# Accumulation helper for the seven-product block matmul in the feed-forward up projection

A Trainium2 kernel in Tile, reviewed for correctness before it was run.

## The reference

~~~python
import math
import jax, jax.numpy as jnp
from jax import lax
import numpy as np
D_MODEL = 1024
BATCH = 1
SEQ = 1024
DEPTH = 2
DEC_BATCH = 1
DEC_SEQ = 32
PAST_LEN = 512
CHUNK = 64
N_EVEN = (DEPTH + 1) // 2
N_ODD = DEPTH // 2
PLE_DIM = 256
D_FF = -(-8 * D_MODEL // (3 * 256)) * 256
DEEPNORM_ALPHA = (2 * DEPTH) ** 0.25
DEEPNORM_BETA = (8 * DEPTH) ** -0.25
POOL_WIDTH = D_MODEL // 2
POOL_WINDOWS = (2, 4, 8, 16)
POOL_GROUP = POOL_WIDTH // len(POOL_WINDOWS)
POOL_HIST = max(POOL_WINDOWS) - 1
CONV_WIDTH = D_MODEL // 2
CONV_K = 3
EVEN_PROJ = POOL_WIDTH + 3 * CONV_WIDTH
SGU_WIDTH = D_MODEL // 2
SGU_BLOCK = 128
SGU_GROUPS = 4
SGU_GDIM = SGU_WIDTH // SGU_GROUPS
SSM_INNER = D_MODEL // 2
SSM_HEADDIM = 64
SSM_HEADS = SSM_INNER // SSM_HEADDIM
SSM_GROUPS = 2
SSM_STATE = 128
SSM_CONV_K = 4
SSM_XBC = SSM_INNER + 2 * SSM_GROUPS * SSM_STATE
ODD_PROJ = 2 * SGU_WIDTH + SSM_INNER + SSM_XBC + SSM_HEADS
MIX_WIDTH = D_MODEL
kernel_name = 'hybrid_pool_conv_sgu_ssd_stream_step'
def layer_norm(x, g, b, eps=1e-5):
    xf = x.astype(jnp.float32)
    mu = jnp.mean(xf, -1, keepdims=True)
    var = jnp.mean(jnp.square(xf - mu), -1, keepdims=True)
    return ((xf - mu) * lax.rsqrt(var + eps) * g + b).astype(x.dtype)
def causal_dw_conv(hist, x, w):
    K, L = w.shape[0], x.shape[1]
    xp = jnp.concatenate([hist.astype(x.dtype), x], axis=1)
    y = w[0] * xp[:, 0:L]
    for k in range(1, K):
        y = y + w[k] * xp[:, k:k + L]
    return y, xp[:, L:]
def pool_mixer(hist, u, pos0, w_grp, scale):
    b, L, c = u.shape
    up = jnp.concatenate([hist.astype(u.dtype), u], axis=1)
    cs = jnp.pad(jnp.cumsum(up.astype(jnp.float32), axis=1), ((0, 0), (1, 0), (0, 0)))
    pos = pos0 + jnp.arange(L)
    uf = u.astype(jnp.float32)
    outs = []
    for gi, win in enumerate(POOL_WINDOWS):
        sl = slice(gi * POOL_GROUP, (gi + 1) * POOL_GROUP)
        end = cs[:, POOL_HIST + 1:POOL_HIST + 1 + L, sl]
        start = cs[:, POOL_HIST + 1 - win:POOL_HIST + 1 - win + L, sl]
        cnt = jnp.minimum(win, pos + 1).astype(jnp.float32)[None, :, None]
        outs.append((end - start) / cnt - uf[..., sl])
    d = jnp.stack(outs, axis=2)
    y = jnp.einsum('blgc,gcd->blgd', d, w_grp.astype(jnp.float32)).reshape(b, L, c) * scale
    return y.astype(u.dtype), up[:, L:]
def short_conv_mixer(hist, b_gate, c_gate, h, w_conv):
    cv, new_hist = causal_dw_conv(hist, c_gate * h, w_conv)
    return b_gate * cv, new_hist
def sgu_mixer(u, v, w_s, b_s, ln_g, ln_b):
    v = layer_norm(v, ln_g, ln_b)
    b, L, _ = u.shape
    blk = min(SGU_BLOCK, L)
    nb = L // blk
    mask = jnp.tril(jnp.ones((blk, blk), bool))
    ws = jnp.where(mask, w_s[:, :blk, :blk], 0.0)
    vb = v.reshape(b, nb, blk, SGU_GROUPS, SGU_GDIM)
    mixed = jnp.einsum('gts,bnsgd->bntgd', ws, vb) + b_s[:, :blk].T[None, None, :, :, None]
    return u * mixed.reshape(b, L, SGU_WIDTH), v
def ssd_scan(x, dt, a, bm, cm, h0):
    f32 = jnp.float32
    b, L, H, P = x.shape
    G, N = bm.shape[2], bm.shape[3]
    R = H // G
    Q = min(CHUNK, L)
    nc = L // Q
    xc = x.astype(f32).reshape(b, nc, Q, G, R, P)
    dtc = dt.astype(f32).reshape(b, nc, Q, G, R)
    bc = bm.astype(f32).reshape(b, nc, Q, G, N)
    cc = cm.astype(f32).reshape(b, nc, Q, G, N)
    acum = jnp.cumsum(dtc * a.reshape(G, R), axis=2)
    causal = jnp.tril(jnp.ones((Q, Q), bool))[:, :, None, None]
    seg = acum[:, :, :, None] - acum[:, :, None, :]
    decay = jnp.exp(jnp.where(causal, seg, -jnp.inf))
    cb = jnp.einsum('bctgn,bcsgn->bctsg', cc, bc)
    m = cb[..., None] * decay * dtc[:, :, None]
    y = jnp.einsum('bctsgr,bcsgrp->bctgrp', m, xc)
    to_end = jnp.exp(acum[:, :, -1:] - acum) * dtc
    s_blk = jnp.einsum('bcsgn,bcsgrp->bcgrpn', bc, xc * to_end[..., None])
    blk_decay = jnp.exp(acum[:, :, -1])
    def step(h, inp):
        s, dcy = inp
        return h * dcy[..., None, None] + s, h
    h_last, h_in = lax.scan(step, h0.astype(f32).reshape(b, G, R, P, N),
                            (jnp.moveaxis(s_blk, 1, 0), jnp.moveaxis(blk_decay, 1, 0)))
    h_in = jnp.moveaxis(h_in, 0, 1)
    y = y + jnp.einsum('bctgn,bcgrpn->bctgrp', cc, h_in) * jnp.exp(acum)[..., None]
    return y.reshape(b, L, H, P), h_last.reshape(b, H, P, N)
def gated_rmsnorm(y, z, w, eps=1e-5):
    g = y * jax.nn.silu(z.astype(jnp.float32))
    gs = g.reshape(*g.shape[:-1], SSM_GROUPS, SSM_INNER // SSM_GROUPS)
    gs = gs * lax.rsqrt(jnp.mean(jnp.square(gs), -1, keepdims=True) + eps)
    return gs.reshape(g.shape) * w
def mamba2_mixer(hist, h0, z, xbc, dt_raw, conv_w, conv_b, dt_bias, a_log, d_skip, norm_w):
    b, L, _ = z.shape
    xc, new_hist = causal_dw_conv(hist, xbc, conv_w)
    xc = jax.nn.silu(xc + conv_b)
    gn = SSM_GROUPS * SSM_STATE
    xs = xc[..., :SSM_INNER].reshape(b, L, SSM_HEADS, SSM_HEADDIM)
    bm = xc[..., SSM_INNER:SSM_INNER + gn].reshape(b, L, SSM_GROUPS, SSM_STATE)
    cm = xc[..., SSM_INNER + gn:].reshape(b, L, SSM_GROUPS, SSM_STATE)
    dt = jax.nn.softplus(dt_raw.astype(jnp.float32) + dt_bias.astype(jnp.float32))
    a = -jnp.exp(a_log.astype(jnp.float32))
    y, h_last = ssd_scan(xs, dt, a, bm, cm, h0)
    y = y + d_skip.astype(jnp.float32)[:, None] * xs.astype(jnp.float32)
    y = gated_rmsnorm(y.reshape(b, L, SSM_INNER), z, norm_w)
    return y.astype(z.dtype), new_hist, h_last.astype(h0.dtype)
def swiglu(x, w1, w3, w2):
    return (jax.nn.silu(x @ w1) * (x @ w3)) @ w2
def trunk(x, ple, pos0, st_pool, st_conv, st_ssm_conv, st_ssm, w):
    new_pool, new_conv, new_v, new_ssm_conv, new_ssm = [], [], [], [], []
    for i in range(DEPTH):
        j = i // 2
        if i % 2 == 0:
            hcat = x @ w['w_in_even'][j]
            a_in = hcat[..., :POOL_WIDTH]
            b_gate = hcat[..., POOL_WIDTH:POOL_WIDTH + CONV_WIDTH]
            c_gate = hcat[..., POOL_WIDTH + CONV_WIDTH:POOL_WIDTH + 2 * CONV_WIDTH]
            h_in = hcat[..., POOL_WIDTH + 2 * CONV_WIDTH:]
            ya, hp = pool_mixer(st_pool[j], a_in, pos0, w['pool_mix_w'][j], w['pool_scale'][j])
            yb, hc = short_conv_mixer(st_conv[j], b_gate, c_gate, h_in, w['conv_w'][j])
            mix = jnp.concatenate([ya, yb], -1) @ w['w_out_even'][j]
            new_pool.append(hp)
            new_conv.append(hc)
        else:
            hcat = x @ w['w_in_odd'][j]
            o1 = 2 * SGU_WIDTH
            o2 = o1 + SSM_INNER
            o3 = o2 + SSM_XBC
            u = jax.nn.gelu(hcat[..., :SGU_WIDTH])
            v = jax.nn.gelu(hcat[..., SGU_WIDTH:o1])
            yc, v_n = sgu_mixer(u, v, w['sgu_w'][j], w['sgu_b'][j], w['sgu_ln_g'][j], w['sgu_ln_b'][j])
            yd, hc, hs = mamba2_mixer(st_ssm_conv[j], st_ssm[j], hcat[..., o1:o2], hcat[..., o2:o3],
                                      hcat[..., o3:], w['ssm_conv_w'][j], w['ssm_conv_b'][j],
                                      w['ssm_dt_bias'][j], w['ssm_a_log'][j], w['ssm_d'][j],
                                      w['ssm_norm_w'][j])
            mix = jnp.concatenate([yc, yd], -1) @ w['w_out_odd'][j]
            new_v.append(v_n)
            new_ssm_conv.append(hc)
            new_ssm.append(hs)
        x = layer_norm(DEEPNORM_ALPHA * x + mix, w['ln1_g'][i], w['ln1_b'][i])
        x = layer_norm(DEEPNORM_ALPHA * x + swiglu(x, w['w_ff1'][i], w['w_ff3'][i], w['w_ff2'][i]),
                       w['ln2_g'][i], w['ln2_b'][i])
        x = x + (ple[i] @ w['w_ple'][i]) * jax.nn.sigmoid(x @ w['w_ple_gate'][i])
    return (x, jnp.stack(new_pool), jnp.stack(new_conv), jnp.stack(new_v),
            jnp.stack(new_ssm_conv), jnp.stack(new_ssm))
def setup_inputs(seed: int = 0) -> dict:
    key = jax.random.key(seed)
    ks = iter(jax.random.split(key, 64))
    f32 = jnp.float32
    NE, NO = N_EVEN, N_ODD
    def nrm(shape, scale):
        return jax.random.normal(next(ks), shape, f32) * scale
    def gain(shape):
        return 1.0 + nrm(shape, 0.02)
    dt0 = jnp.exp(jax.random.uniform(next(ks), (NO, SSM_HEADS), f32, math.log(1e-3), math.log(1e-1)))
    a0 = jax.random.uniform(next(ks), (NO, SSM_HEADS), f32, 1.0, 16.0)
    return {
        'x_prompt': nrm((BATCH, SEQ, D_MODEL), 1.0),
        'x_sample': nrm((DEC_BATCH, DEC_SEQ, D_MODEL), 1.0),
        'p_prompt': nrm((DEPTH, BATCH, SEQ, PLE_DIM), 1.0),
        'p_sample': nrm((DEPTH, DEC_BATCH, DEC_SEQ, PLE_DIM), 1.0),
        'state_pool': nrm((NE, DEC_BATCH, POOL_HIST, POOL_WIDTH), 1.0),
        'state_conv': nrm((NE, DEC_BATCH, CONV_K - 1, CONV_WIDTH), 1.0),
        'state_ssm_conv': nrm((NO, DEC_BATCH, SSM_CONV_K - 1, SSM_XBC), 1.0),
        'state_ssm': nrm((NO, DEC_BATCH, SSM_HEADS, SSM_HEADDIM, SSM_STATE), 0.5),
        'w_in_even': nrm((NE, D_MODEL, EVEN_PROJ), D_MODEL ** -0.5),
        'pool_mix_w': nrm((NE, len(POOL_WINDOWS), POOL_GROUP, POOL_GROUP), POOL_GROUP ** -0.5),
        'pool_scale': 1.0 + nrm((NE, POOL_WIDTH), 0.1),
        'conv_w': nrm((NE, CONV_K, CONV_WIDTH), CONV_K ** -0.5),
        'w_out_even': nrm((NE, MIX_WIDTH, D_MODEL), MIX_WIDTH ** -0.5 * DEEPNORM_BETA),
        'w_in_odd': nrm((NO, D_MODEL, ODD_PROJ), D_MODEL ** -0.5),
        'sgu_w': nrm((NO, SGU_GROUPS, SGU_BLOCK, SGU_BLOCK), SGU_BLOCK ** -0.5),
        'sgu_b': gain((NO, SGU_GROUPS, SGU_BLOCK)),
        'sgu_ln_g': gain((NO, SGU_WIDTH)),
        'sgu_ln_b': nrm((NO, SGU_WIDTH), 0.02),
        'ssm_conv_w': nrm((NO, SSM_CONV_K, SSM_XBC), SSM_CONV_K ** -0.5),
        'ssm_conv_b': nrm((NO, SSM_XBC), 0.02),
        'ssm_dt_bias': dt0 + jnp.log(-jnp.expm1(-dt0)),
        'ssm_a_log': jnp.log(a0),
        'ssm_d': gain((NO, SSM_HEADS)),
        'ssm_norm_w': gain((NO, SSM_INNER)),
        'w_out_odd': nrm((NO, MIX_WIDTH, D_MODEL), MIX_WIDTH ** -0.5 * DEEPNORM_BETA),
        'ln1_g': gain((DEPTH, D_MODEL)),
        'ln1_b': nrm((DEPTH, D_MODEL), 0.02),
        'ln2_g': gain((DEPTH, D_MODEL)),
        'ln2_b': nrm((DEPTH, D_MODEL), 0.02),
        'w_ff1': nrm((DEPTH, D_MODEL, D_FF), D_MODEL ** -0.5),
        'w_ff3': nrm((DEPTH, D_MODEL, D_FF), D_MODEL ** -0.5),
        'w_ff2': nrm((DEPTH, D_FF, D_MODEL), D_FF ** -0.5 * DEEPNORM_BETA),
        'w_ple': nrm((DEPTH, PLE_DIM, D_MODEL), PLE_DIM ** -0.5),
        'w_ple_gate': nrm((DEPTH, D_MODEL, D_MODEL), D_MODEL ** -0.5),
    }
def reference(x_prompt, x_sample, p_prompt, p_sample, state_pool, state_conv, state_ssm_conv, state_ssm,
              w_in_even, pool_mix_w, pool_scale, conv_w, w_out_even,
              w_in_odd, sgu_w, sgu_b, sgu_ln_g, sgu_ln_b, ssm_conv_w, ssm_conv_b, ssm_dt_bias,
              ssm_a_log, ssm_d, ssm_norm_w, w_out_odd,
              ln1_g, ln1_b, ln2_g, ln2_b, w_ff1, w_ff3, w_ff2, w_ple, w_ple_gate):
    w = {
        'w_in_even': w_in_even, 'pool_mix_w': pool_mix_w, 'pool_scale': pool_scale,
        'conv_w': conv_w, 'w_out_even': w_out_even,
        'w_in_odd': w_in_odd, 'sgu_w': sgu_w, 'sgu_b': sgu_b, 'sgu_ln_g': sgu_ln_g, 'sgu_ln_b': sgu_ln_b,
        'ssm_conv_w': ssm_conv_w, 'ssm_conv_b': ssm_conv_b, 'ssm_dt_bias': ssm_dt_bias,
        'ssm_a_log': ssm_a_log, 'ssm_d': ssm_d, 'ssm_norm_w': ssm_norm_w, 'w_out_odd': w_out_odd,
        'ln1_g': ln1_g, 'ln1_b': ln1_b, 'ln2_g': ln2_g, 'ln2_b': ln2_b,
        'w_ff1': w_ff1, 'w_ff3': w_ff3, 'w_ff2': w_ff2, 'w_ple': w_ple, 'w_ple_gate': w_ple_gate,
    }
    bp = x_prompt.shape[0]
    dtp = x_prompt.dtype
    z_pool = jnp.zeros((N_EVEN, bp, POOL_HIST, POOL_WIDTH), dtp)
    z_conv = jnp.zeros((N_EVEN, bp, CONV_K - 1, CONV_WIDTH), dtp)
    z_ssm_conv = jnp.zeros((N_ODD, bp, SSM_CONV_K - 1, SSM_XBC), dtp)
    z_ssm = jnp.zeros((N_ODD, bp, SSM_HEADS, SSM_HEADDIM, SSM_STATE), state_ssm.dtype)
    y_prompt, pool_p, conv_p, _, ssm_conv_p, ssm_p = trunk(
        x_prompt, p_prompt, 0, z_pool, z_conv, z_ssm_conv, z_ssm, w)
    y_sample, pool_s, conv_s, sgu_v_s, ssm_conv_s, ssm_s = trunk(
        x_sample, p_sample, PAST_LEN, state_pool, state_conv, state_ssm_conv, state_ssm, w)
    return (y_prompt, y_sample, pool_p, pool_s, conv_p, conv_s, sgu_v_s, ssm_conv_p, ssm_conv_s, ssm_p, ssm_s)
_first_inputs = setup_inputs
def setup_inputs(seed=0):
    import zlib
    import numpy as np
    out = dict(_first_inputs(seed))
    spreads = {}
    factors = {}
    for name, (base, spread) in spreads.items():
        noise = np.random.default_rng([zlib.crc32(name.encode()), seed]).standard_normal(out[name].shape)
        drawn = base * np.exp(spread * noise) if base else spread * noise
        out[name] = __import__('jax').numpy.asarray(drawn.astype(out[name].dtype))
    for name, factor in factors.items():
        out[name] = (out[name] * factor).astype(out[name].dtype)
    return out
_narrow_inputs = setup_inputs
def setup_inputs(seed=0):
    out = dict(_narrow_inputs(seed))
    wider = {'sgu_b': 12.0, 'sgu_ln_g': 3.37, 'sgu_ln_b': 3.35, 'ssm_d': 12.0, 'ssm_norm_w': 12.0}
    for name, times in wider.items():
        mean = out[name].mean()
        out[name] = (mean + times * (out[name] - mean)).astype(out[name].dtype)
    return out
_drawn_inputs = setup_inputs
def setup_inputs(seed=0):
    import zlib
    import numpy as np
    out = dict(_drawn_inputs(seed))
    spreads = {}
    factors = {}
    for name, (base, spread) in spreads.items():
        noise = np.random.default_rng([zlib.crc32(name.encode()), seed]).standard_normal(out[name].shape)
        drawn = base * np.exp(spread * noise) if base else spread * noise
        out[name] = __import__('jax').numpy.asarray(drawn.astype(out[name].dtype))
    for name, factor in factors.items():
        out[name] = (out[name] * factor).astype(out[name].dtype)
    return out
~~~

## The kernel before

This version read memory that it had not written, or went out of bounds:

~~~text
RuntimeError: Attempt to read data for sbuf tensor s0_1_3010 (id: 173) accessed memory that's potentially conflicting with
  - yf1_135 (line 262, 
~~~

Parts that the change does not touch are left out, as marked.

~~~python
from contextlib import ExitStack
import numpy as np
import concourse.bass as bass
from concourse import mybir
F32 = mybir.dt.float32
F32R = mybir.dt.float32r
AF = mybir.ActivationFunctionType
ALU = mybir.AluOpType
PSUM = bass.MemoryType.PSUM
DRAM = bass.MemoryType.DRAM
P = 128
SEQ, DEC = 1024, 32
T = SEQ + DEC
D = 1024
KD = D // P
DFF = 2816
NF = DFF // P
NG = NF // 2
ALPHA = 4.0**0.25
EPS = 1e-5
CH = [(0, 384), (384, 384), (768, 288)]
TH = T // 2
WINDOWS = (2, 4, 8, 16)
DV = 520
UNIT = 2 * DV
LN_A, LN_B, LN_C, LN_D, LN_S = 4.0, 5.0, 2.0, 4.0, 1.0
SSD_US, SGU_US = 6.0, 6.0
WARM = 4
# ... lines 29 to 36 left out
class Weights:
    AHEAD = 4
# ... lines 39 to 41 left out
    def place(self):
        self.count += 1
        self.rest = None
        return self.pool.tile([P, 2, T], F32R, tag="w", name=f"w{self.count}", bufs=4)
# ... lines 46 to 52 left out
    def raw(self, src):
        self.count += 1
        raw = self.pool.tile([P, T], F32, tag="raw", name=f"raw{self.count}", bufs=2)[:, :src.shape[1]]
        self.nc.sync.dma_start(out=raw, in_=src)
        return raw
    def temp(self, n):
        self.count += 1
        return self.temps.tile([P, TH], F32, tag="bf", name=f"bf{self.count}", bufs=5)[:, :n]
# ... lines 61 to 69 left out
    def _make(self, order):
        for kind, key, src in order:
            if kind == "steps":
                yield from src()
            elif kind == "unit":
                raw = self.raw(src)
                yield key, 2, self.split(self.place()[:, :, :src.shape[1]], raw)
            elif kind == "22":
                yield key, 1, self.split(self.half(), self.raw(src[1][:, 512:1024]))
            else:
                r0, r1 = (self.raw(v) for v in src)
                a11, a12, a21, a22 = (r[:, h * 512:(h + 1) * 512] for r in (r0, r1) for h in range(2))
                own = lambda x: (key, 1, self.split(self.half(), x))
# ... lines 83 to 151 left out
class Kernel:
# ... lines 153 to 174 left out
    def bank(self, tag="mm"):
        self.nbank = getattr(self, "nbank", 0) + 1
        return self.psum.tile([P, 512], F32, tag=tag, name=f"{tag}{self.nbank}", bufs=self.psum_bufs[tag])
# ... lines 178 to 187 left out
    def build(self):
        nc, tc, a = self.nc, self.tc, self.a
        with ExitStack() as ctx:
            const = ctx.enter_context(tc.tile_pool(name="const", bufs=1))
            dram = ctx.enter_context(tc.tile_pool(name="dram", bufs=1, space=DRAM))
            ring = ctx.enter_context(tc.tile_pool(name="ring", bufs=1, side="right"))
# ... lines 194 to 196 left out
            self.stream = const.tile([P, KD, T], F32, name="stream")
# ... lines 198 to 205 left out
            cst = const.tile([P, 3 * P + 64], F32, name="cst")
# ... lines 207 to 209 left out
            prm = const.tile([P, 124], F32, name="prm")
# ... lines 211 to 217 left out
            self.mhalf = const.tile([P, 8], F32, name="mhalf")
            nc.vector.memset(self.mhalf, -0.5)
            self.rD = const.tile([P, 1], F32, name="rD")
# ... lines 221 to 224 left out
            self.spill = dram.tile([P, KD, T], F32, name="spill")
            self.acd = dram.tile([72, P], F32, name="acd")
            self.hidden = [dram.tile([P, 2, 2, NG, TH], F32, name=f"hidden{i}") for i in range(2)]
            for layer in range(2):
                (self.layer1_mixer if layer else self.layer0_mixer)(self.x)
                with ExitStack() as stack:
                    self.hp = stack.enter_context(tc.tile_pool(name=f"h{layer}", bufs=1, reuse_waits="tile"))
                    self.w.temps = self.hp
                    self.tail(layer)
                    self.tp = stack.enter_context(tc.tile_pool(name=f"t{layer}", bufs=1, reuse_waits="tile"))
                    self.psum = stack.enter_context(
                        tc.tile_pool(name=f"psb{layer}", bufs=1, space=PSUM, reuse_waits="tile")
# ... lines 237 to 241 left out
    def operand(self, name, dtype=F32R):
        self.xh, self.xl = (self.const.tile([P, KD, T], dtype, tag=f"x{q}", name=f"x{q}{name}", bufs=1) for q in "hl")
        self.x = [[x[:, :, t0:t0 + n] for x in (self.xh, self.xl)] for t0, n in CH]
    def split(self, x, ks, src):
        nc = self.nc
        nc.scalar.activation(x[0][:, ks, :], src, AF.Copy)
        nc.vector.tensor_tensor(x[1][:, ks, :], src, x[0][:, ks, :].bitcast(F32), op=ALU.subtract)
    def layer0_mixer(self, x):
        nc, tc, a = self.nc, self.tc, self.a
        W = 15 + SEQ + 15 + DEC
        with ExitStack() as ctx:
            mp = ctx.enter_context(tc.tile_pool(name="mix0", bufs=1, reuse_waits="tile"))
            self.psum = ctx.enter_context(
                tc.tile_pool(name="ps0", bufs=1, space=PSUM, reuse_waits="tile")
            )
            self.psum_bufs = {"mm": 6, "ms": 2}
            wg = mp.tile([P, 4, P], F32, name="wg")
            nc.sync.dma_start(out=wg, in_=a["pmix"])
            pool_out = mp.tile([P, 4, 30], F32, name="pool_out")
            conv_out = mp.tile([P, 4, 4], F32, name="conv_out")
            yf = [mp.tile([P, KD, CH[c][1]], F32, tag=f"yf{c}", name=f"yf{c}") for c in range(3)]
# ... lines 263 to 268 left out
            for g0 in (0, 2):
                units = self.w.get(("w_in0", g0), ("w_in0", g0 + 1))
                us = []
                for i in range(2):
                    u = mp.tile([P, W], F32, tag="u", name=f"u{g0 + i}", bufs=2)
# ... lines 274 to 284 left out
                for i, u in enumerate(us):
                    g = g0 + i
                    s, step = u, 1
                    while step < WINDOWS[g]:
                        s2 = mp.tile([P, W], F32, tag="s", name=f"s{g}_{step}", bufs=2)
# ... lines 290 to 293 left out
                    d = mp.tile([P, T], F32, tag="d", name=f"d{g}", bufs=2)
# ... lines 295 to 310 left out
            for i in range(4):
                units = self.w.get(*[("w_in0", 4 + 3 * i + j) for j in range(3)])
                chp = mp.tile([P, 4 + T], F32, tag="chp", name=f"chp{i}", bufs=2)
                nc.vector.memset(chp[:, 0:2], 0.0)
                nc.sync.dma_start(out=chp[:, 2 + SEQ:4 + SEQ], in_=a["hconv"][:, i, :])
                for c, (t0, n) in enumerate(CH):
                    pc, ph, pb = (self.feature_mm(w, x, c, sel=self.in_sel) for w in units)
                    cs = mp.tile([P, 384], F32, tag="cs", name=f"cs{i}_{c}", bufs=2)
# ... lines 319 to 323 left out
                    cv = mp.tile([P, 384], F32, tag="cv", name=f"cv{i}_{c}", bufs=2)
# ... lines 325 to 339 left out
    def layer1_mixer(self, x):
        nc, tc, a = self.nc, self.tc, self.a
        W = 3 + SEQ + 3 + DEC
        with ExitStack() as ctx:
            mp = ctx.enter_context(tc.tile_pool(name="mix1", bufs=1, reuse_waits="tile"))
            self.psum = ctx.enter_context(
                tc.tile_pool(name="ps1", bufs=1, space=PSUM, reuse_waits="tile")
# ... lines 347 to 349 left out
            row = mp.tile([P, 1560], F32, name="row")
# ... lines 351 to 354 left out
            self.ws = mp.tile([P, 4, P], F32, name="ws")
# ... lines 356 to 360 left out
            cout = mp.tile([P, KD, 6], F32, name="cout")
            self.eal = mp.tile([P, 8], F32, name="eal")
            nc.scalar.activation(self.eal, alog, AF.Exp)
            post = self.acc
            cp = tc.tile_pool(name="conv1", bufs=1, reuse_waits="tile")
            cpool = cp.__enter__()
            ws, pres = {}, {}
            for m, c in [(0, 0), (1, 0), (0, 1), (0, 2), (1, 1), (1, 2)] + [(m, c) for m in range(2, 8) for c in range(3)]:
                if c == 0:
                    (ws[m],) = self.w.get(("w_xbc", m))
                    pres[m] = cpool.tile([P, W], F32, tag="pre", name=f"pre{m}", bufs=2)
# ... lines 372 to 383 left out
                cv = cpool.tile([P, 384], F32, tag="scv", name=f"scv{m}_{c}", bufs=2)
# ... lines 385 to 403 left out
            self.sp = ctx.enter_context(tc.tile_pool(name="scan1", bufs=1, reuse_waits="tile"))
            self.u = [mp.tile([P, 4, CH[c][1]], F32, tag=f"u1{c}", name=f"u1{c}") for c in range(3)]
            self.ys = [mp.tile([P, 512], F32, tag=f"ys{tt}", name=f"ys{tt}") for tt in range(9)]
            self.xb = mp.tile([P, 72], F32, name="xb")
            nc.vector.memset(self.xb, 0.0)
            for (tt, c0), ps in self.token_mm("w_dv", x, DV, [(0, 264), (264, 256)]):
                _, _, L = tok_loc(tt)
                if c0 == 0:
                    v = self.sp.tile([P, 512], F32, tag="tmp", name=f"v{tt}", bufs=3)
# ... lines 413 to 421 left out
            for m in range(4):
                (w,) = self.w.get(("w_u", m))
                for c, (t0, n) in enumerate(CH):
                    ps = self.feature_mm(w, x, c, sel=self.in_sel)
                    g = self.sp.tile([P, 512], F32, tag="tmp", name=f"gu{m}_{c}", bufs=3)
# ... lines 427 to 431 left out
            for (tt, _), ps in self.token_mm("w_z", x, 512, [(0, 512)]):
                c, off, L = tok_loc(tt)
                z = self.sp.tile([P, 512], F32, tag="tmp", name=f"z{tt}", bufs=3)
# ... lines 435 to 462 left out
    def token_mm(self, name, x, width, parts):
# ... lines 464 to 466 left out
        def some(job, ps, ks):
# ... lines 468 to 477 left out
            self.passed(3 * len(ks) * cols)
        at = 0
        while at < len(jobs):
            n = 3 if at in (0, len(jobs) - 3) else 1
            split = 6 if at == 0 else 4 if n == 3 else KD
            banks = [self.bank() for _ in range(n)]
            for ks in (range(split), range(split, KD))[:1 + (n > 1)]:
                if at == 0 and ks.start:
                    units += self.w.get((name, 3))
                for job, ps in zip(jobs[at:at + n], banks):
                    some(job, ps, ks)
                    if ks.stop == KD:
                        yield job[:2], ps
            at += n
    def softplus(self):
        nc, mp = self.nc, self.mp
        n = 72
        def t(name):
            return mp.tile([P, n], F32, tag=name, name=name)
# ... lines 497 to 516 left out
    def decays(self):
# ... lines 518 to 521 left out
        self.acum, self.ea = (mp.tile([P, 72], F32, tag=name, name=name) for name in ("acum", "ea"))
# ... lines 523 to 528 left out
        rows = mp.tile([72, P], F32, name="acrows")
# ... lines 530 to 532 left out
    def ssd(self, tt):
# ... lines 534 to 538 left out
        def t(shape, tag, bufs=1):
            return self.sp.tile([P, *shape], F32, tag=tag, name=f"{tag}_{tt}", bufs=bufs)
        eb = t([8, P], "eb", 2)
        E = eb[:, :, :L]
# ... lines 543 to 545 left out
        E = E[:L]
# ... lines 547 to 581 left out
    def ssd_out(self, tt, eb, xdt, xend, xD, bt, dcy):
# ... lines 583 to 585 left out
        tok = slice(off, off + L)
        ea = self.ea[:L, hs]
        def t(shape, tag, bufs=1):
            return self.sp.tile([P, *shape], F32, tag=tag, name=f"{tag}_{tt}", bufs=bufs)
        yi = self.bank("ms")
        for h in range(8):
            nc.tensor.matmul(yi[:L, h * 64:(h + 1) * 64], eb[:L, h, :L], xdt[:L, h, :], start=True, stop=True)
        h0 = self.h
        if tt == 8:
            h0 = t([8, 64], "h", 2)
            nc.sync.dma_start(out=h0, in_=a["hstate"])
        y = self.ys[tt].rearrange("p (h d) -> p h d", h=8)
        yi3 = yi[:L, :].rearrange("p (h d) -> p h d", h=8)
        nc.vector.tensor_tensor(y[:L], xD[:L], yi3, op=ALU.add)
        if h0 is not None:
            yo = self.bank("ms")
            for g in range(2):
                nc.tensor.matmul(
                    yo[:L, g * 256:(g + 1) * 256], post[:, 6 + g, tok], h0[:, 4 * g:4 * g + 4, :],
                    start=True, stop=True,
                )
            yo3 = yo[:L, :].rearrange("p (h d) -> p h d", h=8)
            nc.vector.tensor_tensor(xD[:L], yo3, col(ea, 64), op=ALU.mult)
            nc.vector.tensor_tensor(y[:L], y[:L], xD[:L], op=ALU.add)
        sb = self.bank("ms")
        for g in range(2):
            nc.tensor.matmul(
                sb[:, g * 256:(g + 1) * 256], bt[:L, g * P:(g + 1) * P], xend[:L, 4 * g:4 * g + 4, :],
                start=True, stop=True,
            )
        sb3 = sb.rearrange("p (h d) -> p h d", h=8)
        h1 = t([8, 64], "h", 2)
        if h0 is None:
            nc.vector.tensor_copy(h1, sb3)
        else:
            nc.gpsimd.tensor_tensor(h1, h0, col(dcy, 64), op=ALU.mult)
            nc.vector.tensor_tensor(h1, h1, sb3, op=ALU.add)
        self.h = h1
        if tt >= 7:
            nc.scalar.dma_start(out=a["o_ssm"][:, tt - 7, :], in_=h1.rearrange("p h d -> p (h d)"))
        self.scanned += 1
        if tt < 8:
            self.ssd(tt + 1)
    def gate(self, tt, z):
        nc = self.nc
        _, _, L = tok_loc(tt)
        y, z = self.ys[tt][:L, :], z[:L, :]
        def t(shape, tag, bufs=1):
            return self.sp.tile([P, *shape], F32, tag=tag, name=f"{tag}_{tt}", bufs=bufs)
        nc.vector.tensor_tensor(y, y, z, op=ALU.mult)
        ss, r = t([2], "ss", 2), t([2], "rr", 2)
        for g in range(2):
            s = slice(g * 256, (g + 1) * 256)
            nc.scalar.activation(z[:, s], y[:, s], AF.Square, accum_out=ss[:L, g:g + 1])
        nc.vector.tensor_scalar(
            out=ss[:L], in0=ss[:L], scalar1=1.0 / 256, scalar2=EPS, op0=ALU.mult, op1=ALU.add
        )
        nc.gpsimd.tensor_tensor(r[:L], ss[:L], self.mhalf[:L, 0:2], op=ALU.pow)
        for g in range(2):
            s = slice(g * 256, (g + 1) * 256)
            nc.scalar.activation(y[:, s], y[:, s], AF.Copy, scale=r[:L, g:g + 1])
    def sgu(self, tt, v):
        nc, a = self.nc, self.a
        c, off, L = tok_loc(tt)
        v = v[:L, :]
        st = self.sp.tile([P, 6], F32, tag="vst", name=f"vst{tt}", bufs=2)
        mv = self.sp.tile([P, 2], F32, tag="vmv", name=f"vmv{tt}", bufs=2)
        nc.vector.bn_stats(st[:L], v)
        nc.vector.bn_aggr(mv[:L], st[:L])
        nc.vector.tensor_scalar(out=mv[:L, 1:2], in0=mv[:L, 1:2], scalar1=EPS, scalar2=None, op0=ALU.add)
        nc.gpsimd.tensor_tensor(mv[:L, 1:2], mv[:L, 1:2], self.mhalf[:L, 0:1], op=ALU.pow)
        nc.vector.tensor_scalar(
            out=v, in0=v, scalar1=mv[:L, 0:1], scalar2=mv[:L, 1:2], op0=ALU.subtract, op1=ALU.mult
        )
        nc.vector.tensor_tensor(v, v, self.lg[:L, :], op=ALU.mult)
        nc.vector.tensor_tensor(v, v, self.lb[:L, :], op=ALU.add)
        if tt == 8:
            nc.scalar.dma_start(out=a["o_v"], in_=v)
        self.defer(SGU_US, lambda: self.sgu_out(tt, v))
    def sgu_out(self, tt, v):
        nc = self.nc
        c, off, L = tok_loc(tt)
        ps = self.bank("ms")
        for g in range(4):
            nc.tensor.matmul(
                ps[:, g * L:(g + 1) * L], v[:, g * P:(g + 1) * P], self.ws[:L, g, :L], start=True, stop=True
            )
        ps3 = ps[:, :4 * L].rearrange("p (g t) -> p g t", g=4)
        nc.vector.tensor_tensor(self.u[c][:, :, off:off + L], ps3, self.bs[:, :, :L], op=ALU.add)
    def tail(self, layer):
        nc, tc = self.nc, self.tc
        with ExitStack() as ctx:
            self.lp = ctx.enter_context(tc.tile_pool(name=f"lna{layer}", bufs=1, reuse_waits="tile"))
            self.psum = ctx.enter_context(
                tc.tile_pool(name=f"psa{layer}", bufs=1, space=PSUM, reuse_waits="tile")
            )
            self.psum_bufs = {"mm": 6, "ms": 2}
            for g in range(layer, 2):
                units = self.w.get(*[(f"w_out{layer}", 4 * g + i) for i in range(4)])
                x = self.down(units, self.x, [4 * g + k for k in range(4)], 4, g == 0, 2 * layer if g else None)
            h = self.pair("c", layer, 0)
            ws = [self.w.get((f"w1_{layer}", f), (f"w3_{layer}", f)) for f in range(2)]
            for c, (t0, n) in enumerate(CH):
                for f in range(2):
                    pa, pb = (self.feature_mm(w, x, c, sel=self.in_sel) for w in ws[f])
                    hc = h[:, f, t0:t0 + n]
                    nc.scalar.activation(hc, pa[:, :n], AF.Silu)
                    nc.vector.tensor_tensor(hc, hc, pb[:, :n], op=ALU.mult)
            self.flush()
            self.keep(layer, 0, h)
    def pair(self, tag, layer, g):
        return self.hp.tile([P, 2, T], F32, tag=tag, name=f"{tag}{layer}_{g}")
    def keep(self, layer, g, h):
        for f in range(2):
            self.nc.sync.dma_start(
                out=self.hidden[layer][:, f, :, g, :], in_=h[:, f, :].rearrange("p (a t) -> p a t", a=2)
            )
    def up(self, layer):
        nc = self.nc
        t1, t2, t3 = (
            [t[:, o:o + 4, :] for o in (0, 4)] for t in (self.area(f"t{i}", f"sum{layer}", F32R) for i in (1, 2, 3))
        )
        lo, up, h1, h2 = slice(0, 4), slice(4, 8), slice(0, TH), slice(TH, T)
        b11, b21, b22, t4 = (
            [x[:, k, t] for x in (self.xh, self.xl)] for k, t in ((lo, h1), (up, h1), (up, h2), (lo, h2))
        )
        self.ops = {1: b11, 2: b21, 3: b22, 4: t4, 5: t1, 6: t2, 7: t3}
        self.begin(layer)
        last = self.block_sums(t1, t2, t3, t4)
        s, h = self.pair("s", layer, 1), self.pair("c", layer, 1)
        for dst, w in ((s, 1), (h, 3)):
            p1 = self.product((layer, w, 1), 1)
            for m, t in ((0, 0), (1, 0), (0, 1)):
                self.copy(dst, (m, t), p1)
            self.add(dst, (0, 0), self.product((layer, w, 1), 2))
            self.add(dst, (0, 1), self.product((layer, w, 1), 3))
        for dst, w in ((s, 1), (h, 3)):
            p6 = self.product((layer, w, 1), 6)
            self.add(dst, (0, 1), p6)
            self.add(dst, (1, 0), p6)
            last(w - 1)
            self.add(dst, (1, 0), self.product((layer, w, 1), 7))
            last(w)
            p5 = self.product((layer, w, 1), 5)
            self.add(dst, (0, 1), p5)
            self.add(dst, (1, 1), p5, (1, 0))
        for dst, w in ((s, 1), (h, 3)):
            gate = s if w == 3 else None
            self.add(dst, (1, 0), self.product((layer, w, 1), 4))
            for at in ((1, 1), (0, 0), (0, 1), (1, 0)):
                self.act(dst, at, gate)
        self.keep(layer, 1, h)
        for g in range(2, NG):
            s = self.pair("s", layer, g)
            self.quad((layer, 1, g), s, None)
            h = self.pair("c", layer, g)
            self.quad((layer, 3, g), h, s, g == NG - 1)
            self.keep(layer, g, h)
    def area(self, tag, name, dtype=F32):
        return self.tp.tile([P, 8, TH], dtype, tag=tag, name=f"{tag}{name}", bufs=1)
    def block_sums(self, t1, t2, t3, t4):
        st, w = self.stream, self.w
        def split(parts, k, x):
            hi, lo = (p[:, k, :] for p in parts)
            self.nc.scalar.activation(hi, x, AF.Copy)
            self.nc.vector.tensor_tensor(lo, x, hi.bitcast(F32), op=ALU.subtract)
        b = [[st[:, i, t:t + TH] for i in (k, k + 4) for t in (0, TH)] for k in range(4)]
        for k, (b11, b12, b21, b22) in enumerate(b):
            x = w.sub(b22, b12)
            split(t3, k, x)
            split(t2, k, w.sub(x, b11, ALU.add))
        for k, (b11, b12, b21, b22) in enumerate(b):
            split(t1, k, w.sub(b12, b11))
        def last(k):
            b11, b12, b21, b22 = b[k]
            hi, lo = (v[:, k, :].bitcast(F32) for v in t2)
            split(t4, k, w.sub(w.sub(b21, hi), lo))
        return last
    def product(self, key, i, ps=None):
        nc, x = self.nc, self.ops[i]
        (w,), add = self.w.get(key), ps is not None
        ps = ps if add else self.quads()
        for k in range(4):
            ks = slice(k * P, (k + 1) * P)
            for j, (q, r) in enumerate(((0, 0), (1, 0), (0, 1))):
                for a in range(2):
                    nc.tensor.matmul(
                        ps[:, a, :TH // 2], w[q][:, ks], x[r][:, k, a * TH // 2:(a + 1) * TH // 2],
                        start=not add and k == 0 and j == 0, stop=k == 3 and j == 2, skip_group_check=add,
                    )
        self.passed(12 * TH)
        return ps
    @staticmethod
    def block(dst, m, t):
        return dst[:, m, t * TH:(t + 1) * TH].rearrange("p (a t) -> p a t", a=2)
    @staticmethod
    def used(ps):
        return ps[:, :, :TH // 2]
    def copy(self, dst, at, ps):
        self.nc.scalar.activation(self.block(dst, *at), self.used(ps), AF.Copy)
    def add(self, dst, at, ps, to=None):
        self.nc.vector.tensor_tensor(
            self.block(dst, *(to or at)), self.block(dst, *at), self.used(ps), op=ALU.add
        )
    def act(self, dst, at, gate, ps=None):
        nc, x = self.nc, self.block(dst, *at)
        src = x if ps is None else self.used(ps)
        if gate is None:
            nc.scalar.activation(x, src, AF.Silu)
        else:
            nc.vector.tensor_tensor(x, src, self.block(gate, *at), op=ALU.mult)
    def quad(self, key, dst, gate, last=False):
        u = self.product(key, 1)
        self.copy(dst, (0, 0), u)
        self.add(dst, (0, 0), self.product(key, 2))
        self.act(dst, (0, 0), gate)
        self.product(key, 6, u)
        self.copy(dst, (0, 1), u)
        v = self.product(key, 5)
        self.copy(dst, (1, 1), v)
        if last:
            self.load(1)
        self.product(key, 7, u)
        self.add(dst, (1, 1), u)
        self.act(dst, (1, 1), gate)
        if last:
            self.load(2)
        self.product(key, 3, v)
        self.add(dst, (0, 1), v)
        self.act(dst, (0, 1), gate)
        if last:
            self.load(3)
        self.product(key, 4, u)
        self.act(dst, (1, 0), gate, u)
    def quads(self):
        self.nbank = getattr(self, "nbank", 0) + 1
        return self.psum.tile([P, 2, 512], F32, tag="q", name=f"q{self.nbank}", bufs=self.psum_bufs["q"])
    ORDER = (1, 7, 6, 4, 5, 2, 3)
    def begin(self, layer):
        tiles = self.tiles = {}
        tags = "t2", "t3", "t1"
        def find(name):
            if name not in tiles:
                if name in tags:
                    tiles[name] = self.area(name, f"down{layer}")
                else:
                    self.operand(f"down{layer}", F32)
                    tiles["xh"], tiles["xl"] = self.xh, self.xl
            return tiles[name]
        def rows(spec):
            return [
                ("x" + q, k + i, slice(t * TH, (t + 1) * TH)) for q, k, t, n in spec for i in range(n)
            ]
        def row(i):
            return tags[i // 8], i % 8, slice(0, TH)
        self.find = find
        self.places = {
            "b1": [row(2 * j) for j in range(NG)],
            "y": [row(2 * j + 1) for j in range(NG)],
            "b12": rows([("h", 0, 0, 4), ("l", 0, 0, 4), ("h", 4, 0, 2), ("l", 4, 0, 1)]),
            "b22": rows([("h", 4, 1, 4), ("l", 4, 1, 4), ("h", 0, 1, 2), ("l", 0, 1, 1)]),
            "z": rows([("h", 6, 0, 2), ("l", 6, 0, 2), ("h", 2, 1, 2), ("l", 2, 1, 2), ("l", 5, 0, 1), ("l", 1, 1, 1)])
            + [row(22)],
        }
        self.row = lambda i: find(row(i)[0])[:, row(i)[1]]
        w2, hd = self.a[f"w2_{layer}"], self.hidden[layer]
        weight = {"11": w2[0], "21": w2[1], "12": w2[2], "22": w2[3]}
        moving = {b: hd[:, int(b[1]) - 1, int(b[2]) - 1] for b in ("b11", "b12", "b21", "b22")}
        self.raws, queue = {}, []
        def load(due, at, name, src, j, n):
            def go():
                if at is None:
                    raw = self.w.raw(src[:, j:j + n, :].rearrange("p j m -> p (j m)"))
                    for i in range(n):
                        self.raws[name, j + i] = raw[:, i * 512:(i + 1) * 512]
                    return
                cols = src.shape[2]
                where = self.places[at][j:j + n]
                tile, row, tok = where[0]
                if n == 2 and where[1][0] == tile and where[1][2] == tok:
                    step = where[1][1] - row
                    out = find(tile)[:, row:row + step + 1:step, tok][:, :, :cols]
                    self.nc.sync.dma_start(out=out, in_=src[:, j:j + 2, :])
                else:
                    for i, (tile, row, tok) in enumerate(where):
                        self.nc.sync.dma_start(out=find(tile)[:, row, tok][:, :cols], in_=src[:, j + i, :])
            queue.append((due, go))
        for j in range(0, NG, 2):
            n, stage = min(2, NG - j), j // 4 + 1
            load(stage if j < NG - 1 else 4, "b1", "b11", moving["b11"], j, n)
            load(stage if j < NG - 1 else 4, "y", "11", weight["11"], j, n)
        for j in range(0, NG, 2):
            n = min(2, NG - j)
            load(10, "b22", "b22", moving["b22"], j, n)
            load(10, "b12", "b12", moving["b12"], j, n)
            load(10, "z", "21", weight["21"], j, n)
        for first, what in ((22, (None,)), (33, ("b1", None)), (55, ("y",))):
            for j in range(0, NG, 2):
                n = min(2, NG - j)
                for at in what:
                    name = {"b1": "b21", "y": "12", None: "22"}[at]
                    src = moving[name] if name[0] == "b" else weight[name]
                    load(10 + first + j - (5 if at is None else 10), at, name, src, j, n)
        self.queue = sorted(queue, key=lambda q: q[0])
    def load(self, now):
        while self.queue and self.queue[0][0] <= now:
            self.queue.pop(0)[1]()
    def steps(self, layer):
        nc, w = self.nc, self.w
        def at(name, j):
            tile, row, tok = self.places[name][j]
            r = self.find(tile)[:, row, tok]
            return r[:, 0:512] if name in "yz" else r
        def to(out, a, b, op=ALU.subtract):
            nc.vector.tensor_tensor(out, a, b, op=op)
            return out
        for i in self.ORDER:
            for j in range(NG):
                b1, b12, b22, y, z = (at(n, j) for n in ("b1", "b12", "b22", "y", "z"))
                place = w.place()
                t, s = place[:, :, 0:TH], place[:, :, TH:TH + 512]
                if i == 1:
                    x, v = b1, y
                elif i == 7:
                    x, v = to(b12, b22, b12), to(z, y, z)
                elif i == 6:
                    x, v = to(b12, b12, b1, ALU.add), to(z, self.raws["22", j], z)
                elif i == 4:
                    x, v = w.sub(b1, b12), self.raws["22", j]
                elif i == 5:
                    x, v = w.sub(b22, b12), w.sub(z, y, ALU.add)
                elif i == 2:
                    x, v = b1, y
                else:
                    x, v = b22, y
                t, s = w.split(t, x), w.split(s, v)
                if i == 2:
                    to(y, y, z)
                yield (layer, i, j), 2, (t, s)
    def final(self, layer):
        nc, st = self.nc, self.stream
        u, u7 = (
            self.pair(tag, layer, "u").rearrange("p f (a b t) -> p (f a) b t", a=2, b=2) for tag in ("c", "s")
        )
        def out(i, t, m):
            return st[:, 4 * i + m, t * TH:(t + 1) * TH].rearrange("p (a t) -> p a t", a=2)
        begins = {1: [(0, 0)], 5: [(0, 1), (1, 1)]}
        adds = {2: [(0, 0)], 4: [(1, 0)], 3: [(0, 1)]}
        self.step_no, later = 0, []
        for i in self.ORDER:
            ps = [self.quads() for _ in range(4)]
            groups = [(0, 1)] + [(j,) for j in range(2, NG - 2)] + [(NG - 2, NG - 1)]
            for js in groups:
                self.load(10 + self.step_no)
                self.step_no += len(js)
                ops = self.w.get(*[(layer, i, j) for j in js])
                for _ in range(min(2, len(later))):
                    later.pop(0)()
                for m in range(4):
                    ms = slice(m * P, (m + 1) * P)
                    for j, (x, v) in zip(js, ops):
                        for n, (q, r) in enumerate(((0, 0), (1, 0), (0, 1))):
                            for a in range(2):
                                nc.tensor.matmul(
                                    ps[m][:, a, :TH // 2], v[q][:, ms], x[r][:, a * TH // 2:(a + 1) * TH // 2],
                                    start=j == 0 and n == 0, stop=j == NG - 1 and n == 2,
                                )
                    self.passed(3 * TH * len(js))
                    if js[-1] < NG - 1:
                        continue
                    p = ps[m][:, :, :TH // 2]
                    for b in begins.get(i, ()):
                        o = out(*b, m)
                        nc.vector.scalar_tensor_tensor(out=o, in0=o, scalar=ALPHA, in1=p, op0=ALU.mult, op1=ALU.add)
                    for b in adds.get(i, ()):
                        o = out(*b, m)
                        nc.vector.tensor_tensor(o, o, p, op=ALU.add)
                    if i == 1:
                        nc.scalar.activation(u[:, m], p, AF.Copy)
                    if i == 7:
                        nc.scalar.activation(u7[:, m], p, AF.Copy)
                    if i == 6:
                        nc.vector.tensor_tensor(u[:, m], u[:, m], p, op=ALU.add)
                    if i == 3 and m == 0:
                        self.operand(f"gate{layer}")
                        self.done2 = [0, 0]
                    if i == 3 and m == 1:
                        self.norm2(layer, 0)
                        self.passed(0)
            def plus(o, a, b):
                later.append(lambda: nc.vector.tensor_tensor(o, a, b, op=ALU.add))
            for m in range(4):
                if i == 6:
                    o = out(1, 0, m)
                    plus(u7[:, m], u7[:, m], u[:, m])
                    later.append(lambda o=o, m=m: nc.vector.scalar_tensor_tensor(
                        out=o, in0=o, scalar=ALPHA, in1=u7[:, m], op0=ALU.mult, op1=ALU.add
                    ))
                if i == 5:
                    plus(out(0, 1, m), out(0, 1, m), u[:, m])
                    plus(out(1, 1, m), out(1, 1, m), u7[:, m])
            if i == 2:
                assert not later
# ... lines 989 to 1020 left out
    def ple(self, layer):
        out = []
        for f in range(2):
            t = self.w.place() if f else self.hp.tile([P, 2, T], F32R, tag="c", name=f"c{layer}p")
            out.append(self.w.split(t, self.w.raw(self.a["pT"][layer][:, f, :])))
        yield ("p", layer), 2, out
    def embed(self, layer):
# ... lines 1028 to 1050 left out
        for t in range(2):
# ... lines 1052 to 1075 left out
            if layer == 0:
                tok = slice(t * TH, (t + 1) * TH)
                x = [v[:, :, tok] for v in (self.xh, self.xl)]
                for k in range(0, KD, 2):
                    self.split(x, slice(k, k + 2), self.stream[:, k:k + 2, tok])
    def products(self, ps, units, src, ks, c, m, js):
        kk, n = len(ks), CH[c][1]
        mm = 8 // kk
        for j in js:
            o = (j * mm + m % mm) * P
            self.mm3(
                ps[:, :n], units[m // mm], (slice(None), slice(o, o + P)), src[c], ks[j], 0, n, j == 0, j == kk - 1
            )
        self.passed(3 * len(js) * n)
    def down(self, units, src, ks, kk, first, ln=None):
        mm = 8 // kk
        out = Later(self)
        for c, (t0, n) in enumerate(CH):
            S = None
            for ui, w in enumerate(units):
                for mi in range(mm):
                    m = ui * mm + mi
                    ps = self.bank("mm")
                    self.products(ps, units, src, ks, c, m, range(kk))
                    self.evacuate(c, m, ps[:, :n], first)
                if ln is not None:
                    S = self.sums(ln, c, ui, S)
# ... lines 1103 to 1106 left out
    def sums(self, ln, c, i, S):
        nc = self.nc
        n = CH[c][1]
        def t(tag):
            return self.lp.tile([P, 2, 384], F32, tag=tag, name=f"{tag}{ln}_{c}_{i}", bufs=2)[:, :, :n]
# ... lines 1112 to 1124 left out
    def norm(self, ln, c, S, acc, x, n, done, wait=LN_A, rows=None):
# ... lines 1126 to 1138 left out
        def second(st):
            stats(st, 1)
            sm = lp.tile([P, 2, nt], F32, tag="sm", name=f"sm{ln}_{c}", bufs=2)
            rn = lp.tile([P, 2, nt], F32, tag="rn", name=f"rn{ln}_{c}", bufs=2)
# ... lines 1143 to 1150 left out
            for i in range(2):
                for j in range(0, nt, 3):
# ... lines 1153 to 1155 left out
                    else:
                        d = lp.tile([P, 3 * P], F32, tag=f"dg{i}", name=f"dg{ln}_{c}_{i}", bufs=1)
# ... lines 1158 to 1203 left out
def _units(w, kk, perm=None):
    K, M = w.shape
# ... lines 1206 to 1269 left out
_OUTS = {
# ... lines 1271 to 1273 left out
def kernel(**inputs):
# ... lines 1275 to 1280 left out
    for name, v in arrays.items():
        a[name] = nc.dram_tensor(name, v.shape, F32, kind="ExternalInput").ap()
    for name, shape in _OUTS.items():
        a[name] = nc.dram_tensor(name, shape, F32, kind="ExternalOutput").ap()
# ... lines 1285 to 1297 left out
~~~

## The change

The up projection multiplies 2×2 blocks with seven products instead of eight and combines them into the four output quarters of a `[P, 2, T]` tile. For group 1 the products arrive in a different order from the later groups, so the partial sums are collected in SBUF while the operand sums are still being prepared. The helper `add` adds a PSUM product to a quarter. Its optional last argument now names the quarter that is read, so quarter (1,1) can start from the sum already held in (1,0) plus product 5.

~~~diff
--- before.py
+++ after.py
@@ -782,11 +782,11 @@
     def used(ps):
         return ps[:, :, :TH // 2]
     def copy(self, dst, at, ps):
         self.nc.scalar.activation(self.block(dst, *at), self.used(ps), AF.Copy)
-    def add(self, dst, at, ps, to=None):
+    def add(self, dst, at, ps, src=None):
         self.nc.vector.tensor_tensor(
-            self.block(dst, *(to or at)), self.block(dst, *at), self.used(ps), op=ALU.add
+            self.block(dst, *at), self.block(dst, *(src or at)), self.used(ps), op=ALU.add
         )
     def act(self, dst, at, gate, ps=None):
         nc, x = self.nc, self.block(dst, *at)
         src = x if ps is None else self.used(ps)
~~~

## The check

The check is the build for the chip, then a run in the instruction-level simulator with its race detector on. The run must end, and the outputs must be finite and agree with the reference within bounds. The ways it can end:

A. it passes
B. a data race: two accesses to the same memory (SBUF, PSUM or DRAM) that nothing orders, a PSUM bank conflict among them
C. a semaphore race: a wait that different increments can meet, or an increment or clear that is not ordered with a wait and can change what the wait sees
D. deadlock or hang: instructions wait on each other for ever, whether the build finds the cycle, the simulator stops, or the run times out
E. NaN or inf turns up in an output or on the way
F. wrong values: finite, but they differ from the reference by more than the check allows
G. a read of memory that was never written or still holds another tile's data, or an access out of bounds
H. the build refuses the kernel: no space, an operand or instruction that the hardware rules do not allow, or a check of the builder such as low-precision accumulation
I. the chip stops the program with an error

## The review, before the run

**The earlier fault.** The only four-argument call in the code shown is `self.add(dst, (1, 1), p5, (1, 0))`. Under the old helper it wrote (1,0) and read (1,1). Nothing in `up` had written (1,1) by then, so the read met bytes still owned by `yf1`, as the message says. The new body writes `self.block(dst, *at)` and reads `self.block(dst, *(src or at))`. That call therefore writes (1,1) from (1,0) plus p5. Three-argument calls are unchanged, because `src or at` gives `at`.

**Initialisation of s and h, group 1.**
- p1 is copied to (0,0), (1,0) and (0,1).
- (1,1) is first written by the changed call.
- The four `act` calls follow, so each quarter is written before it is read. The same loop body serves `h`.

**Algebra, against `quad`.**
- (0,0) = P1+P2 in both.
- (0,1) = P1+P3, then +P6, then +P5. `quad` gives P1+P6+P5+P3.
- (1,0) = P1, then +P6, then +P7, which stands when p5 is taken. (1,1) is then P1+P6+P7+P5, as in `quad`.
- (1,0) then gains P4 in the last loop, giving P1+P6+P7+P4. The new call no longer modifies (1,0), so p5 does not leak into it.

**Operands.**
- t1 = b12−b11, t3 = b22−b12, t2 = t3+b11 and t4 = b21−t2. These are the right sums for the signs above.
- `last` runs for k = 0, 1 under w = 1 and for k = 2, 3 under w = 3. All four slices of t4 exist before either P4.
- t4 overwrites the low-k, second-half part of `xh`/`xl`. P1, P2 and P3 read b11, b21 and b22, which are other regions.

**Ordering.** The P7 add to (1,0), the p5 read of (1,0) and the P4 add to (1,0) are all VectorE operations on one tracked tile. They stay in a read-after-write and write-after-read chain. The s activations precede the h multiplications, which read s as the gate. Input and output of the changed call are disjoint quarters, so no partial overlap arises.

**PSUM.** Each product tile is `[P, 2, 512]` in F32, with half `a` in its own 2 KiB bank, and 264 columns are used. `start` is set at k=0, j=0 for each half. The Trainium skill, "PSUM — Partial Sum Buffer", says the clearing covers one bank, so the halves do not disturb each other. p5 is read twice and never accumulated into again. The changed instruction has one PSUM input and one SBUF input, within that page's limit for VectorE.

**Slots and deadlock.** No tile, tag or allocation changes. The earlier version built and ran as far as this read. One read and one write swap places in a straight VectorE sequence, so no slot cycle is added.

**Later reuse.** In the last `quad`, `load(1)` follows the last t2 product, `load(2)` follows the last t3 product and `load(3)` follows the last t1 product. In `final`, six deferred-work concerns reduce to one count: 8 closures after i = 6 and 8 after i = 5, popped two per group over nine groups. They finish in time, and `assert not later` agrees.

**Numerics.** At most three fp32 additions per quarter, with hi/lo splits in the matmuls as elsewhere. No new cancellation.

**Least trust.** The weight generator for group 1 is mostly not shown. Products there run 1,2,3 for both matrices, then 6,7,5, then 4, while `quad` runs 1,2,6,5,7,3,4. All seven share the key `(layer, w, 1)`, so a mismatch would give finite wrong numbers. The separate `"22"` kind, which supplies the weight for a late product 4, suggests the order was written to match. Everything after the earlier stop is also unproven by that run.

Chances: A 0.78, B 0.03, C 0.01, D 0.02, E 0.01, F 0.09, G 0.04, H 0.01, I 0.01.

Forecast: A.

## The result

The version read memory that it had not written, or went out of bounds.

~~~text
RuntimeError: Attempt to read data for sbuf tensor t2down0_7193 (id: 392) accessed memory that's potentially conflicting with
  - t2sum0_2960 (line 745, 
~~~

## The repair

A later version passed the same check. Against the failing version:

~~~diff
--- before.py
+++ after.py
@@ -795,22 +795,22 @@
         else:
             nc.vector.tensor_tensor(x, src, self.block(gate, *at), op=ALU.mult)
     def quad(self, key, dst, gate, last=False):
         u = self.product(key, 1)
         self.copy(dst, (0, 0), u)
         self.add(dst, (0, 0), self.product(key, 2))
         self.act(dst, (0, 0), gate)
         self.product(key, 6, u)
         self.copy(dst, (0, 1), u)
+        if last:
+            self.load(1)
         v = self.product(key, 5)
         self.copy(dst, (1, 1), v)
-        if last:
-            self.load(1)
         self.product(key, 7, u)
         self.add(dst, (1, 1), u)
         self.act(dst, (1, 1), gate)
         if last:
             self.load(2)
         self.product(key, 3, v)
         self.add(dst, (0, 1), v)
         self.act(dst, (0, 1), gate)
         if last:
~~~

## Why

**Where the read comes from.** The message names `t2down0`, the tile that `find` makes through `self.area(name, f"down{layer}")`. It conflicts with `t2sum0`, made through the same `area` by `up`. Counted from the diff's hunk header, line 745 is the `return self.tp.tile([P, 8, TH], ...)` of `area`. Both tiles have tag `t2` with `bufs=1`, so they share one slot. The simulator met a read of `t2down0` where its bytes still belonged to `t2sum0`: nothing had been loaded there yet.

**Who writes `t2down0` first.** `row(i)` puts rows 0 to 7 in `t2`. These are `b1` and `y` for j = 0 to 3. Their loads carry `stage = j // 4 + 1`, which is 1 for j = 0 and j = 2. The first call of `load` that can issue them is `self.load(1)`.

**Who reads it first.** `steps` starts with i = 1, the first entry of `ORDER`. At j = 0 it takes `x, v = b1, y` and runs `w.split(t, x)` and `w.split(s, v)`, which read rows 0 and 1 of `t2`. `steps` has no call site in the code shown. By the kind "steps" and the keys that it yields, which `final` asks of `self.w.get`, it is run by the weight generator, through `yield from src()` in `_make`, when `w.get` fetches ahead. `AHEAD = 4` is taken as the distance.

**The order.** `quad` takes its products in the order 1, 2, 6, 5, 7, 3, 4. In the last group, once product 6 has been taken, four weights remain: 5, 7, 3 and 4. Once product 5 has been taken, three remain, so the fourth ahead is the first item of `steps`. The failing version had

`v = self.product(key, 5)` / `self.copy(dst, (1, 1), v)` / `if last:` / `self.load(1)`

The `self.w.get(key)` inside product 5 therefore emitted the j = 0 step before `load(1)` had emitted the DMA that fills its rows.

**The repair.** `self.load(1)` now stands before `self.product(key, 5)`. Only that product and the `copy` changed sides with it. `copy` touches `dst` and `v`. The matmuls of product 5 read `t1`, since `self.ops[5]` is `t1`. The fetch inside product 5 is all that is left to have read `t2down0`, and the passing run agrees.

The place is tight on the later side. `load(1)` follows product 6, the last reader of the `t2` operand sums, and must precede the get of product 5. The loads then come before the step in code order, and the step depends on them, so this cures the fault and does not merely silence the check. The repair shown holds no other change.

**The reviewed change.** The new `add` has no part in this fault. It removed the earlier failure: the read of `s0_1` against `yf1` no longer stops the run. The position of `load(1)` was already in the earlier version, and the run stopped before reaching it.

**Not settled.** The body of `get` is not printed, so its exact refill rule is inferred from `AHEAD = 4`, the order of the products, and the two runs. The message does not say whether the row of `b1` or that of `y` was read first.

## On a chip

By the code, yes: the step for i = 1, j = 0 would split whatever the slot held, probably the old operand sums of `t2sum0`, instead of `b11` and its weight, and the down projection would come out wrong. This rests on the order of the code alone; no run on a chip is shown.

## The review in hindsight

The review settled the right line with half a check: "In the last `quad`, `load(1)` follows the last t2 product, `load(2)` follows the last t3 product and `load(3)` follows the last t1 product." That shows the old tiles are finished with. It assumed, without looking, that nothing reads the new tile before the load.

The lines to ask about were printed: `AHEAD = 4`, `yield from src()` in `_make`, the `w.get` inside `product`, and `x, v = b1, y` in `steps`. After product 5 only 7, 3 and 4 remain in `quad`, so a fetch four ahead reaches the first step, which reads `t2` rows 0 and 1. The refill rule itself was left out, but these lines were enough to raise the doubt.

The review's least-trusted place, the weight generator, was the right area, but it looked there for a mismatch of weights (letter F), not for reads made early. Its account of `add` was right and the run bears it out: that failure is gone. Its remark that everything after the earlier stop was unproven also held, yet G was given only 0.04.

## What to carry to other kernels

When a generator prefetches operands, its reads are emitted at the call that fetches ahead, not where the result is used. For each load, check that it comes before the first fetch that can reach a reader of the new tile in the slot, counting the items left against the fetch distance. When a version follows an early failure, trace the code beyond that stop as if it were new, since that run did not reach it.
